# A change to a kernel

A Trainium2 kernel in raw Bass. Each change is traced through the code before it is run; then its result is given, and at the end why.

## The inputs

From the reference program:

~~~python
D_MODEL = 2048
BATCH = 1
SEQ = 256
DEPTH = 1
DEC_BATCH = 8
DEC_SEQ = 16
PAST_LEN = 256
CHUNK = 64
D_POOL = D_MODEL // 4
POOL_WINDOWS = (2, 4, 8, 16)
N_POOL_GROUPS = len(POOL_WINDOWS)
POOL_GROUP = D_POOL // N_POOL_GROUPS
POOL_HIST = max(POOL_WINDOWS) - 1
D_ATTN = D_MODEL - D_POOL
HEAD_DIM = 64
V_DIM = 2 * HEAD_DIM
N_HEADS = D_ATTN // V_DIM
ROT_DIM = HEAD_DIM // 4
ROPE_THETA = 500000.0
Q_BLOCK = 128
D_IN = D_POOL + 3 * D_ATTN
PEER_HEADS = 8
N_KEYS = 128
N_EXPERTS = N_KEYS * N_KEYS
D_KEY = 256
D_HALF = D_KEY // 2
PEER_TOPK = 16
PEER_BLOCK = 128
EPS = 1e-6
kernel_name = "hybrid_pool_diffattn_peer_stream_step"
_drawn_inputs = setup_inputs
def setup_inputs(seed: int = 0) -> dict:
    key = jax.random.key(seed)
    ks = jax.random.split(key, 24)
    f32 = jnp.float32
    nrm = lambda k, shp: jax.random.normal(k, shp, f32)
    return {
        "x_prompt": nrm(ks[0], (BATCH, SEQ, D_MODEL)),
        "x_sample": nrm(ks[1], (DEC_BATCH, DEC_SEQ, D_MODEL)),
        "cache_k": nrm(ks[2], (DEPTH, DEC_BATCH, PAST_LEN, N_HEADS, 2, HEAD_DIM)),
        "cache_v": nrm(ks[3], (DEPTH, DEC_BATCH, PAST_LEN, N_HEADS, V_DIM)),
        "state_pool": nrm(ks[4], (DEPTH, DEC_BATCH, POOL_HIST, D_POOL)),
        "norm1_g": 1.0 + 0.02 * nrm(ks[5], (DEPTH, D_MODEL)),
        "w_in": nrm(ks[6], (DEPTH, D_MODEL, D_IN)) * D_MODEL ** -0.5,
        "w_pool": nrm(ks[7], (DEPTH, N_POOL_GROUPS, POOL_GROUP, POOL_GROUP)) * POOL_GROUP ** -0.5,
        "pool_scale": 1.0 + 0.02 * nrm(ks[8], (DEPTH, D_POOL)),
        "q_norm_g": 1.0 + 0.02 * nrm(ks[9], (DEPTH, HEAD_DIM)),
        "k_norm_g": 1.0 + 0.02 * nrm(ks[10], (DEPTH, HEAD_DIM)),
        "lambda_q1": 0.1 * nrm(ks[11], (DEPTH, HEAD_DIM)),
        "lambda_k1": 0.1 * nrm(ks[12], (DEPTH, HEAD_DIM)),
        "lambda_q2": 0.1 * nrm(ks[13], (DEPTH, HEAD_DIM)),
        "lambda_k2": 0.1 * nrm(ks[14], (DEPTH, HEAD_DIM)),
        "subln_g": 1.0 + 0.02 * nrm(ks[15], (DEPTH, V_DIM)),
        "w_out": nrm(ks[16], (DEPTH, D_MODEL, D_MODEL)) * D_MODEL ** -0.5,
        "norm2_g": 1.0 + 0.02 * nrm(ks[17], (DEPTH, D_MODEL)),
        "w_pq": nrm(ks[18], (DEPTH, D_MODEL, PEER_HEADS * D_KEY)) * D_MODEL ** -0.5,
        "sub_keys": nrm(ks[19], (DEPTH, 2, N_KEYS, D_HALF)) * D_HALF ** -0.5,
        "u_tab": nrm(ks[20], (DEPTH, N_EXPERTS, D_MODEL)) * D_MODEL ** -0.5,
        "v_tab": nrm(ks[21], (DEPTH, N_EXPERTS, D_MODEL)) * PEER_HEADS ** -0.5,
    }
def setup_inputs(seed=0):
    import zlib
    import numpy as np
    out = dict(_drawn_inputs(seed))
    spreads = {}
    factors = {'pool_scale': 50.08, 'q_norm_g': 2.983, 'subln_g': 36.058, 'norm2_g': 19.117}
    for name, (base, spread) in spreads.items():
        noise = np.random.default_rng([zlib.crc32(name.encode()), seed]).standard_normal(out[name].shape)
        drawn = base * np.exp(spread * noise) if base else spread * noise
        out[name] = __import__('jax').numpy.asarray(drawn.astype(out[name].dtype))
    for name, factor in factors.items():
        out[name] = (out[name] * factor).astype(out[name].dtype)
    return out
~~~

## The kernel

This version passes the check below. Parts that the changes do not touch are left out, as marked.

~~~python
import math
from contextlib import ExitStack
import numpy as np
import concourse.bass as bass
from concourse import mybir
P = 128
D = 2048
KC = D // P
SEQ, DEC_B, DEC_S, PAST = 256, 8, 16, 256
NT = (SEQ + DEC_B * DEC_S) // P
T = NT * P
DPOOL, DATT, HEADS, HD, VD = 512, 1536, 12, 64, 128
NG = 3
HG = HEADS // NG
# ... lines 15 to 19 left out
QS = HD ** -0.5
NEG = -3.0e38
W = 512
KQ = 4
TB = 16
NTB = T // TB
N_WIN, N_WOUT, N_WPQ = 40, 16, 16
BASE_POOL = 36
BASE_WOUT = N_WIN
BASE_WPQ = BASE_WOUT + N_WOUT
BASE_U = BASE_WPQ + N_WPQ
BASE_V = BASE_U + P
N_PARTS = 18
U_ROUTE = NT * N_PARTS
# ... lines 34 to 39 stand in the diff
    c = np.zeros((P, C_END), np.float32)
    c[:, C_ID:C_ID + P] = np.eye(P, dtype=np.float32)
    c[:, C_IOTA:C_IOTA + P] = np.arange(P, dtype=np.float32)
    inv = np.float32(500000.0) ** (-np.arange(0, 16, 2, dtype=np.float32) / np.float32(16))
    pos = np.concatenate([np.arange(SEQ), PAST + np.arange(P) % DEC_S]).astype(np.float32)
    ang = (pos[:, None] * inv[None, :].astype(np.float32)).astype(np.float32)
    rope = np.stack([np.cos(ang), np.sin(ang)], 1).astype(np.float32)
    c[:, C_ROPE:C_PM] = rope.reshape(NT, P, 16).transpose(1, 0, 2).reshape(P, 48)
# ... lines 48 to 59 left out
def hybrid_layer(nc, I, O):
    F32, F32R, U32 = mybir.dt.float32, mybir.dt.float32r, mybir.dt.uint32
    ALU, ACT, AX = mybir.AluOpType, mybir.ActivationFunctionType, mybir.AxisListType
    ds = bass.ds
    ctx = ExitStack()
    with ctx:
# ... lines 66 to 69 left out
        def at(name, kb, shape, dt=F32):
            return nc.alloc_sbuf_tensor_at(name, shape, dt, offset=base + int(kb * KB))
        xTh = at("xT_hi", 0, [P, KC, T], F32R)
        xTl = at("xT_lo", 24, [P, KC, T], F32R)
        ringH = at("ring_hi", 48, [P, 2, D], F32R)
        ringL = at("ring_lo", 64, [P, 2, D], F32R)
        raw = at("raw", 80, [P, 2, D])
# ... lines 77 to 79 left out
        MX, WK = 101.5, 149.5
        mixTh = at("mixT_hi", MX, [P, KC, T], F32R)
        mixTl = at("mixT_lo", MX + 24, [P, KC, T], F32R)
        gqk = prm[:, 0:128].rearrange("p (c d) -> p c d", c=2)
        pscale = prm[:, 128:132]
        subg = prm[:, 132:133]
# ... lines 86 to 103 left out
        xin = at("x_tiles", WK, [P, NT, D])
        gbc = at("norm_gain", WK + 24, [P, D])
        junk = at("squares", WK + 32, [P, D])
        xs = at("x_normed", WK + 40, [P, 2, D])
        qk = at("qk", WK, [P, 2, NT, GW])
        vs = at("v_new", WK + 12, [P, NT, GW])
# ... lines 110 to 118 left out
        Ps = at("p_sample", WK + 50, [P, 384])
        Ms = at("combine", WK + 51.5, [P, P])
        wTs = at("wT_sample", WK + 52, [P, 3, P])
        qcur = at("q_blockdiag", WK + 53.5, [P, HG, 32])
# ... lines 123 to 135 stand in the diff
        keyT = at("keysT", MX + 30, [P, 2, P])
        keyr = at("keys_raw", MX + 31, [P, 2, P])
        rT = at("route_T", WK + 48, [P, 3, T])
        onesA = at("onehot_a", WK + 40, [P, 2, 4, P])
# ... lines 140 to 150 left out
        route = at("route", MX + 43, [P, NT, 3, PH * TOPK])
        bst = at("route_stats", WK + 54, [P, 2, PH])
        gsb = at("g_block", WK + 24, [P, 2, P, TB])
        uT = at("u_turned", MX + 24, [P, 2, D])
        aout = at("gelu_out", MX + 40, [P, 2, T])
        zero = at("zeros", WK + 55.5, [P, W])
        gt = at("g_tile", MX, [P, 2, NTB, 8 * TB])
        at_ = at("a_tile", MX + 24, [P, 2, 2, T])
        wt = at("w_tile", MX + 30, [P, 2, 2, T])
        psum = ctx.enter_context(nc.psum_tensor("banks", [P, 8, 512], F32))
        bank = [psum[:, i, :] for i in range(8)]
        pS = [psum[:, 1:3, 0:P], psum[:, 1:3, P:3 * P]]
        Gd = nc.dram_tensor("g_dense", (NTB, P, P * TB), F32, kind="Internal").ap()
        Ad = nc.dram_tensor("a_dense", (P, P, T), F32, kind="Internal").ap()
        names = {}
# ... lines 166 to 172 stand in the diff
        hi_done, lo_done, split_used = sem("hi_done"), sem("lo_done"), sem("split_used")
        n_rt, xs_ready, tr_ready, tr_hi, tr_free = (sem(x) for x in ("n_rt", "xs_ready", "tr_ready", "tr_hi", "tr_free"))
        n_sq = sem("n_sq")
        lam_a, lam_b, lam_c = sem("lam_sums"), sem("lam_exp"), sem("lam_ready")
        proj_ready, proj_free = sem("proj_ready"), sem("proj_free")
        q_sq, q_ss, q_rt, qk_ready = sem("q_sq"), sem("q_ss"), sem("q_rt"), sem("qk_ready")
        kv_stored = sem("kv_stored")
        sT, sTe = sem("s_T"), sem("s_Te")
        p_tr, p_qkT, p_S, p_mx, p_exp, p_W, p_WT, p_WTe, p_o, p_oe = (sem("p_" + x) for x in "tr qkT S mx exp W WT WTe o oe".split())
        kc_in = [sem("k_cache_in0"), sem("k_cache_in1")]
        vc_in = [sem("v_cache_in0"), sem("v_cache_in1")]
        s_q, s_kt, s_kTe, s_S, s_mx, s_exp, s_M, s_w, s_we, s_o, s_oe = (sem("s_" + x) for x in "q kt kTe S mx exp M w we o oe".split())
        o_sq, o_ss, o_rt, o_n, o_t, o_hi, o_lo = (sem("o_" + x) for x in "sq ss rt n t hi lo".split())
        pl_in, pl_zero, pl_tr, pl_up, pl_d, pl_mm, pl_hi, pl_lo = (sem("pl_" + x) for x in "in zero tr up d mm hi lo".split())
        pool_out = sem("pool_out")
        h_in, h_done = sem("h_in"), sem("h_done")
        key_in, key_tr, key_ev, qT_rdy, qT_ev, sc_rdy, sc_ev = (sem(x) for x in "key_in key_tr key_ev qT_rdy qT_ev sc_rdy sc_ev".split())
        cur_ready, cur_free, best_rdy, best_exp, rt_ready, rt_tr, rt_ev = (sem(x) for x in "cur_ready cur_free best_rdy best_exp rt_ready rt_tr rt_ev".split())
        ab_ready, g_mm, g_ev = sem("ab_ready"), sem("g_mm"), sem("g_ev")
        g_store = [sem("g_store0"), sem("g_store1")]
        u_turn, gelu_done = sem("u_turn"), sem("gelu_done")
        a_store = [sem("a_store0"), sem("a_store1")]
        a_in = [sem("a_in0"), sem("a_in1")]
        gg_in = [sem("gt_in0"), sem("gt_in1")]
        w_mult, wh_done, wl_done, z_done, acc_done, y_done = (sem(x) for x in "w_mult wh_done wl_done z_done acc_done y_done".split())
        y_out = sem("y_out")
        g_free, a_free = sem("g_free"), sem("a_free")
        pool_passed, dve_passed = sem("pool_passed"), sem("dve_passed")
        ident = cst[:, C_ID:C_ID + P]
        iota = cst[:, C_IOTA:C_IOTA + P]
        u_v = I["u_tab"][0].rearrange("(r i q) (a d) -> a i q r d", r=4, i=32, q=P, a=4)
        v_v = I["v_tab"][0].rearrange("(p q) d -> p q d", q=P)
        def wait_block(eng, t, blk, n_last):
            if t < NT - 1:
                eng.wait_ge(proj_ready, blk * 2 + (t + 1))
            else:
                eng.wait_ge(split_used, n_last + 3)
        block = ctx.enter_context(nc.Block())
        @block.sync
        def _(sp):
            def load(n, slot, parts, free):
                sp.wait_ge(free[0], free[1])
                for dst, src in parts:
                    sp.dma_start(dst, src).then_inc(raw_ready[slot], 16)
            def weight_step(n, slot, w, kq, cols):
                load(n, slot, [(raw[:, slot, k * W:(k + 1) * W], w[(kq * KQ + k) * P:(kq * KQ + k + 1) * P, cols])
                               for k in range(KQ)], (lo_done, n + 1))
            with sp.Fori(0, NG) as g:
                for s in range(12):
                    blk, kq = divmod(s, 4)
                    weight_step(g * 12 + s, s % 2, I["w_in"][0], kq, ds(g * GW + DPOOL + blk * DATT, W))
# ... lines 224 to 231 stand in the diff
                    n = nb * 4 + (BASE_WPQ + kq)
                    load(n, kq % 2, [(raw[32 * a:32 * a + 32, kq % 2, :].rearrange("p (b n) -> p b n", b=KQ),
                                      pq[a, :, kq * KQ:(kq + 1) * KQ, ds(nb * W, W)]) for a in range(4)], (lo_done, n + 1))
            with sp.Fori(0, P // 2) as mp:
                for k in range(2):
                    m = mp * 2 + k
                    load(m, k, [(raw[32 * a:32 * a + 32, k, :].rearrange("p (q r d) -> p q r d", r=4, q=1),
                                 u_v[a, :, ds(m, 1), :, :]) for a in range(4)], (u_turn, m + 1))
# ... lines 240 to 243 left out
            for dh in range(2):
                with sp.Fori(0, 8) as it:
                    for s in range(8):
                        v = it * 8 + (dh * 64 + s)
                        n = it * 8 + (dh * 64 + s + BASE_V)
                        slot = s % 2
                        if s % 4 == 0:
                            sp.wait_ge(w_mult, it * 8 + (dh * 64 + s + 4))
                            q16 = it * 2 + s // 4
                            sp.dma_start(gt[:, s // 4, :, :],
                                         Gd.rearrange("b p x -> p b x")[:, :, ds(q16 * P, P)]).then_inc(gg_in[s // 4], 16)
                        sp.wait_ge(w_mult, it * 8 + (dh * 64 + s + 7))
                        i2 = it * 16 + 2 * s
                        sp.dma_start(at_[:, slot, :, :], Ad[ds(i2, 2), :, :].rearrange("q p t -> p q t")).then_inc(a_in[slot], 16)
                        load(n, slot, [(raw[32 * a:32 * a + 32, slot, :].rearrange("p (q d) -> p q d", q=2),
                                        v_v[32 * a:32 * a + 32, ds(i2, 2), dh * 1024:(dh + 1) * 1024]) for a in range(4)],
                             (lo_done, n + 1))
            sp.wait_ge(y_done, 12)
            for t in range(2):
                sp.dma_start(O["y_prompt"][0, t * P:(t + 1) * P, :], hh[:, t, :]).then_inc(y_out, 16)
            sp.dma_start(O["y_sample"].rearrange("b s d -> (b s) d"), hh[:, 2, :]).then_inc(y_out, 16)
            sp.wait_ge(y_out, 48)
            sp.wait_ge(kv_stored, NG * 96)
            sp.wait_ge(pool_out, 16 * 9)
        @block.gpsimd
# ... lines 269 to 274 stand in the diff
            pool.wait_ge(tr_free, 12)
            with pool.Fori(0, NG) as g:
                for b in range(DEC_B):
                    j = b % 2
                    loop_wait(s_kt, g * 8 + (b + 1))
                    kv = I["cache_k"][0, b].rearrange("(c p) h m e -> p c (h m e)", p=P)
                    pool.dma_start(kc[:, j, :, :], kv[:, :, ds(g * GW, GW)]).then_inc(kc_in[j], 16)
                    loop_wait(s_o, g * 8 + (b + 1))
                    vv = I["cache_v"][0, b].rearrange("(c p) h e -> p c (h e)", p=P)
                    pool.dma_start(vc[:, j, :, :], vv[:, :, ds(g * GW, GW)]).then_inc(vc_in[j], 16)
                    if b == 1:
                        loop_wait(qk_ready, g * 2 + 2)
                        loop_wait(proj_free, g * 9 + (3 + 9))
# ... lines 288 to 291 left out
                        for t in range(2):
                            pool.dma_start(kp[t * P:(t + 1) * P, ds(g * GW, GW)], qk[:, 1, t, :]).then_inc(kv_stored, 16)
                            pool.dma_start(vp[t * P:(t + 1) * P, ds(g * GW, GW)], vs[:, t, :]).then_inc(kv_stored, 16)
                        pool.dma_start(ks[:, ds(g * GW, GW)], qk[:, 1, 2, :]).then_inc(kv_stored, 16)
                        pool.dma_start(vv[:, ds(g * GW, GW)], vs[:, 2, :]).then_inc(kv_stored, 16)
            pool.wait_ge(proj_free, 3 + 30)
            pool.dma_start(O["pool_prompt"][0, 0], ptok[P - HIST:P, 1, :]).then_inc(pool_out, 16)
            for b in range(DEC_B):
                pool.dma_start(O["pool_sample"][0, b], ptok[16 * b + 1:16 * b + 16, 2, :]).then_inc(pool_out, 16)
            def store_gelu(m, k):
                loop_wait(gelu_done, m + 3)
                pool.dma_start(Ad[ds(m, 1), :, :].rearrange("o p x -> (o p) x"), aout[:, k, :]).then_inc(a_store[k], 16)
# ... lines 304 to 310 left out
            with pool.Fori(0, NTB // 2) as it:
                for sl in range(2):
# ... lines 313 to 316 left out
                    pool.dma_start(Gd[ds(it * 2 + sl, 1), :, :].rearrange("o p x -> (o p) x"),
# ... lines 318 to 323 left out
        @block.scalar
        def _(act):
            A = nc.scalar.activation
            for one in (p_oe, s_kTe, s_exp, s_we, s_oe, rt_ev):
# ... lines 328 to 344 stand in the diff
                act.wait_ge(split_used, n + 1)
                A(ringH[:, slot, :], raw[:, slot, :], ACT.Copy).then_inc(hi_done, 1)
            def norm_part(p, src, ready):
                for t in range(NT):
# ... lines 349 to 351 left out
                A(rtx, ssx, ACT.Sqrt, scale=1.0 / D, bias=epsv).then_inc(n_rt, 1)
                for t in range(NT):
                    for q in range(4):
                        n = p * 12 + t * 4 + q
# ... lines 356 to 362 stand in the diff
            norm_part(0, xin, lambda t: (x_in[t], 16))
            for s in range(AHEAD):
                split_hi(s, s % 2)
            with act.Fori(0, NG) as g:
                def evac_block(blk, tiles=range(NT)):
                    dst = qk[:, blk, :, :] if blk < 2 else vs[:, :, :]
                    for t in tiles:
                        wait_block(act, t, g * 3 + blk, g * 12 + (4 * blk + 3))
                        A(dst[:, t, :], bank[t][:, :], ACT.Copy).then_inc(proj_free, 1)
                for s in range(AHEAD, 12):
                    split_hi(g * 12 + s, s % 2)
                    m = s // 4 - 1
                    if s in (4, 8):
                        evac_block(m)
                        act.wait_ge(proj_free, g * 9 + (3 + 3 * m + 3))
                        A(sq[:, m * 3 * GW:(m + 1) * 3 * GW], qk[:, m, :, :].rearrange("p b c -> p (b c)"), ACT.Square).then_inc(q_sq, 1)
                    if s in (5, 9):
                        act.wait_ge(q_ss, g * 2 + (m + 1))
                        A(rt48[:, 24 * m:24 * m + 24], ss48[:, 24 * m:24 * m + 24], ACT.Sqrt, scale=1.0 / HD, bias=epsv).then_inc(q_rt, 1)
# ... lines 382 to 414 left out
                for b in range(DEC_B):
# ... lines 416 to 430 left out
                    if b in (0, 2):
                        split_hi(g * 12 + (12 + b // 2), b // 2)
                    if b == 7:
                        split_hi(g * 12 + 14, 0)
# ... lines 435 to 438 left out
                A(sq[:, 0:D], oall[:, :, :].rearrange("p a b -> p (a b)"), ACT.Square).then_inc(o_sq, 1)
                act.wait_ge(o_ss, g + 1)
                A(ro16, so16, ACT.Sqrt, scale=1.0 / VD, bias=epsv).then_inc(o_rt, 1)
                for i in range(4):
                    act.wait_ge(o_t, g * 4 + (i + 1))
                    if i < 2:
                        A(mixTh[:, ds(g * 4 + (4 + 2 * i), 2), 0:SEQ], bank[3 + i][:, :].rearrange("p (h t) -> p h t", h=2),
                          ACT.Copy, scale=subg).then_inc(o_hi, 1)
                    else:
                        for b in range(4):
                            c0 = SEQ + 16 * (4 * (i - 2) + b)
                            last = A(mixTh[:, ds(g * 4 + 4, 4), c0:c0 + 16],
                                     bank[3 + i][:, b * P:(b + 1) * P].rearrange("p (h t) -> p h t", h=4)[:, :, 0:16],
                                     ACT.Copy, scale=subg)
                        last.then_inc(o_hi, 1)
                act.wait_ge(kv_stored, g * 96 + 96)
            for kq in range(AHEAD, 4):
                split_hi(BASE_POOL + kq, kq % 2)
            act.wait_ge(o_lo, 13)
            act.wait_ge(kv_stored, NG * 96)
            act.dma_start(hist[0:DEC_B * HIST, :], I["state_pool"][0].rearrange("b j c -> (b j) c")).then_inc(pl_in, 16)
            act.dma_start(wpl[:, :, :], I["w_pool"][0].rearrange("g c d -> c g d")).then_inc(pl_in, 16)
# ... lines 461 to 466 stand in the diff
            for gg in range(4):
                act.wait_ge(pl_tr, gg + 1)
                A(ub[:, gg, 16:272], bank[3 + gg][:, 0:256], ACT.Copy)
                A(ub[:, gg, 272:528].rearrange("p (b s) -> p b s", b=8)[:, :, 16:32],
                  bank[3 + gg][:, 256:384].rearrange("p (b s) -> p b s", b=8), ACT.Copy).then_inc(pl_up, 1)
            act.wait_ge(pl_tr, 5)
            for gg in range(4):
# ... lines 474 to 489 stand in the diff
            A(keyT[:, :, :].rearrange("p c k -> p (c k)"), bank[7][:, 0:256], ACT.Copy).then_inc(key_ev, 1)
            def score_evac(nb):
                for t in range(NT):
                    act.wait_ge(sc_rdy, nb * 3 + t + 1)
                    A(scores[:, t, nb * W:(nb + 1) * W], bank[4 + t][:, :], ACT.Copy).then_inc(sc_ev, 1)
            for nb in range(4):
                for kq in range(4):
                    split_hi(BASE_WPQ + nb * 4 + kq, kq % 2)
                    if kq == 1 and nb > 0:
                        score_evac(nb - 1)
                for sub in range(4):
                    if sub < 3:
                        act.wait_ge(qT_rdy, nb * 3 + sub + 1)
                    else:
                        act.wait_ge(split_used, BASE_WPQ + nb * 4 + 3 + 3)
                    A(qTk[:, sub, :], bank[sub][:, 0:T], ACT.Copy).then_inc(qT_ev, 1)
            score_evac(3)
            act.wait_ge(sc_ev, 12)
            def u_hi(m, k):
                act.wait_ge(u_turn, m + 3)
                act.wait_ge(split_used, m + (BASE_U + 1))
                A(ringH[:, k, :].rearrange("p (b r i) -> p r b i", b=KC, r=4),
                  uT[:, k, :].rearrange("p (r b i) -> p r b i", r=4, b=KC), ACT.Copy).then_inc(hi_done, 1)
            def gelu(m, k):
                act.wait_ge(split_used, m + (BASE_U + 3))
                act.wait_ge(a_free, m + 1)
                A(aout[:, k, :], bank[k][:, 0:T], ACT.Gelu_apprx_tanh).then_inc(gelu_done, 1)
            u_hi(0, 0)
            with act.Fori(0, NT) as t:
                act.wait_ge(cur_free, t + 1)
                A(sc[:, :, :].rearrange("p a b -> p (a b)"), scores[:, ds(t, 1), :].rearrange("p o x -> p (o x)"), ACT.Copy).then_inc(cur_ready, 1)
# ... lines 521 to 528 left out
            A(rT[:, :, :].rearrange("p a t -> p (a t)")[:, 0:2 * T].rearrange("p (c t) -> p c t", c=2),
              psum[:, 4:6, 0:T], ACT.Copy)
            A(rT[:, 2, :], bank[6][:, 0:T], ACT.Copy).then_inc(rt_ev, 1)
# ... lines 532 to 552 left out
            for dh in range(2):
                with act.Fori(0, 8) as it:
                    for s in range(8):
                        split_hi_v = it * 8 + (BASE_V + dh * 64 + s)
                        split_hi(split_hi_v, s % 2)
# ... lines 558 to 560 left out
        def _(dve):
# ... lines 562 to 572 left out
                V.tensor_scalar(tmp, tmp, -0.5, 1.5, ALU.mult, ALU.add)
                drain()
                V.tensor_tensor(r, r, tmp, ALU.mult)
                drain()
            for one in (o_lo, cur_free):
# ... lines 578 to 584 stand in the diff
            V.tensor_reduce(lamin[:, 0:2], xs[:, 1, 512:640].rearrange("p (m e) -> p m e", m=2), AX.X, ALU.add).then_inc(lam_a, 1)
            dve.wait_ge(lam_b, 1)
            V.tensor_tensor(lamv, lame[:, 0:1], lame[:, 1:2], ALU.subtract)
            drain()
# ... lines 589 to 594 left out
            def split_lo(n, slot):
                dve.wait_ge(hi_done, n + 1)
                V.tensor_tensor(ringL[:, slot, :], raw[:, slot, :], ringH[:, slot, :].bitcast(F32), ALU.subtract).then_inc(lo_done, 1)
            def norm_part(p, src, gain):
                dve.wait_ge(n_rt, p + 1)
                refined_rsqrt(rrx, rtx, ssx, nwt[:, 0:3], D)
                dve.wait_ge(*gain)
                def scaled(t):
                    if t == 2:
                        dve.wait_ge(tr_ready, p * 12 + 4)
                    if p == 0:
                        V.scalar_tensor_tensor(out=xs[:, t % 2, :], in0=src[:, t, :], scalar=rrx[:, t:t + 1], in1=gbc[:, :],
                                               op0=ALU.mult, op1=ALU.mult).then_inc(xs_ready, 1)
                    else:
                        for a in range(4):
                            last = V.scalar_tensor_tensor(
                                out=xs[:, t % 2, :].rearrange("p (b a j) -> p a b j", b=KC, a=4)[:, a, :, :],
                                in0=src[:, t, a * 512:(a + 1) * 512].rearrange("p (b j) -> p b j", b=KC), scalar=rrx[:, t:t + 1],
                                in1=gbc[:, a * 512:(a + 1) * 512].rearrange("p (b j) -> p b j", b=KC),
# ... lines 614 to 628 left out
            norm_part(0, xin, (g_in1, 16))
            dve.wait_ge(tr_free, 12)
            for s in range(AHEAD):
                split_lo(s, s % 2)
            with dve.Fori(0, NG) as g:
                rope = cst[:, C_ROPE:C_PM].rearrange("p (t c e) -> p t c e", t=NT, c=2)
# ... lines 635 to 702 left out
                for b in range(DEC_B):
# ... lines 704 to 714 left out
                    if b in (2, 4):
                        split_lo(g * 12 + (12 + b // 2 - 1), b // 2 - 1)
                    if b == 7:
                        split_lo(g * 12 + 14, 0)
                dve.wait_ge(o_sq, g + 1)
                V.tensor_reduce(so16, sq[:, 0:D].rearrange("p (a e) -> p a e", e=VD), AX.X, ALU.add).then_inc(o_ss, 1)
# ... lines 721 to 724 left out
                V.tensor_tensor(oall[:, :, :], oall[:, :, :], rn16.unsqueeze(2).broadcast_to([P, 16, VD]), ALU.mult).then_inc(o_n, 1)
                for i in range(4):
                    dve.wait_ge(o_hi, g * 4 + (i + 1))
                    if i < 2:
                        mh = mixTh[:, ds(g * 4 + (4 + 2 * i), 2), 0:SEQ]
                        ml = mixTl[:, ds(g * 4 + (4 + 2 * i), 2), 0:SEQ]
                        V.scalar_tensor_tensor(out=ml, in0=bank[3 + i][:, :].rearrange("p (h t) -> p h t", h=2), scalar=subg,
                                               in1=mh.bitcast(F32), op0=ALU.mult, op1=ALU.subtract).then_inc(o_lo, 1)
                    else:
                        for b in range(4):
                            c0 = SEQ + 16 * (4 * (i - 2) + b)
                            last = V.scalar_tensor_tensor(
                                out=mixTl[:, ds(g * 4 + 4, 4), c0:c0 + 16],
                                in0=bank[3 + i][:, b * P:(b + 1) * P].rearrange("p (h t) -> p h t", h=4)[:, :, 0:16], scalar=subg,
                                in1=mixTh[:, ds(g * 4 + 4, 4), c0:c0 + 16].bitcast(F32), op0=ALU.mult, op1=ALU.subtract)
# ... lines 740 to 750 stand in the diff
            for g in range(4):
                lo_c = 2 * w - 1
# ... lines 753 to 758 stand in the diff
                V.scalar_tensor_tensor(out=dT[:, g, 16:SEQ], in0=dsts[g][:, g, 32:272], scalar=wn, in1=ub[:, g, 32:272],
                                       op0=ALU.mult, op1=ALU.subtract)
                V.scalar_tensor_tensor(out=dT[:, g, SEQ:T].rearrange("p (b s) -> p b s", b=8),
                                       in0=dsts[g][:, g, 272:528].rearrange("p (b s) -> p b s", b=8)[:, :, 16:32], scalar=wn,
                                       in1=ub[:, g, 272:528].rearrange("p (b s) -> p b s", b=8)[:, :, 16:32],
                                       op0=ALU.mult, op1=ALU.subtract)
# ... lines 765 to 770 stand in the diff
                                       in1=mixTh[:, gg, :].bitcast(F32), op0=ALU.mult, op1=ALU.subtract).then_inc(pl_lo, 1)
            def add_residual(nb):
                for t in range(NT):
# ... lines 774 to 783 stand in the diff
            for s in range(16):
                split_lo(BASE_WPQ + s, s % 2)
            dve.drain().then_inc(u_turn, 2)
            def turn(m, k):
# ... lines 788 to 790 left out
            def u_lo(m, k):
                dve.wait_ge(hi_done, m + (BASE_U + 1))
                V.tensor_tensor(ringL[:, k, :].rearrange("p (b r i) -> p r b i", b=KC, r=4),
                                uT[:, k, :].rearrange("p (r b i) -> p r b i", r=4, b=KC),
                                ringH[:, k, :].bitcast(F32).rearrange("p (b r i) -> p r b i", b=KC, r=4), ALU.subtract).then_inc(lo_done, 1)
# ... lines 796 to 798 left out
            def route_index(t, c, part):
                if part == 0:
                    V.tensor_tensor(eqb[:, :, :, :], bhf[:, c].unsqueeze(3).broadcast_to(full),
                                    cst[:, C_IOTA:C_IOTA + 16].unsqueeze(1).unsqueeze(1).broadcast_to(full), ALU.is_equal)
                elif part == 1:
                    V.tensor_tensor(eqb[:, :, :, :], eqb[:, :, :, :], tfh[:, :, c:c + 1, :].broadcast_to(full), ALU.mult)
                else:
                    V.tensor_reduce(route[:, ds(t, 1), 1 + c, :].rearrange("p o (h k) -> p (o h) k", h=PH), eqb[:, :, :, :], AX.X, ALU.add)
            def routing_part(t, j):
# ... lines 808 to 814 left out
                elif j in (1, 4):
# ... lines 816 to 818 left out
                elif j == 2:
                    for i in range(16):
                        V.match_replace(sc[:, i, :], tv[:, i, 0:8], sc[:, i, :], NEG)
                elif j == 5:
                    V.tensor_copy(tf[:, :, :], ti[:, :, :]).then_inc(cur_free, 1)
                    V.tensor_tensor(cand[:, :, :].rearrange("p h (a b) -> p h a b", a=TOPK), tvh[:, :, 0, :].unsqueeze(3).broadcast_to(full),
                                    tvh[:, :, 1:2, :].broadcast_to(full), ALU.add)
                elif j in (6, 9):
# ... lines 827 to 829 left out
                elif j in (7, 10):
# ... lines 831 to 836 left out
                elif j == 11:
# ... lines 838 to 841 left out
                    V.tensor_tensor(bv[:, :, :], bv[:, :, :], bst[:, 0, :].unsqueeze(2).broadcast_to([P, PH, TOPK]), ALU.subtract).then_inc(best_rdy, 1)
# ... lines 843 to 845 left out
                else:
# ... lines 847 to 852 left out
                    V.tensor_tensor(route[:, ds(t, 1), 0, :].rearrange("p o (h k) -> p (o h) k", h=PH), bv[:, :, :],
                                    bst[:, 1, :].unsqueeze(2).broadcast_to([P, PH, TOPK]), ALU.mult).then_inc(rt_ready, 1)
# ... lines 855 to 891 left out
            for dh in range(2):
                with dve.Fori(0, 8) as it:
                    for s in range(8):
                        slot = s % 2
                        dve.wait_ge(a_in[slot], it * 64 + 16 * (dh * 32 + s // 2 + 1))
                        dve.wait_ge(gg_in[s // 4], it * 16 + 16 * (dh * 8 + 1))
                        V.tensor_tensor(wt[:, slot, :, :].rearrange("p q (b t) -> p q b t", t=TB),
                                        at_[:, slot, :, :].rearrange("p q (b t) -> p q b t", t=TB),
                                        gt[:, s // 4, :, :].rearrange("p b (q t) -> p q b t", q=8)[:, 2 * (s % 4):2 * (s % 4) + 2, :, :],
                                        ALU.mult).then_inc(w_mult, 1)
                        split_lo(it * 8 + (BASE_V + dh * 64 + s), slot)
                        dve.wait_ge(wh_done, it * 8 + (dh * 64 + s + 1))
                        V.tensor_tensor(xTl[:, 2 * slot:2 * slot + 2, :], wt[:, slot, :, :],
                                        xTh[:, 2 * slot:2 * slot + 2, :].bitcast(F32), ALU.subtract).then_inc(wl_done, 1)
                dve.wait_ge(acc_done, dh + 1)
                for t in range(NT):
                    for c in range(2):
                        ysl = hh[:, t, dh * 1024 + c * W:dh * 1024 + (c + 1) * W]
                        V.tensor_tensor(ysl, bank[2 * t + c][:, :], ysl, ALU.add).then_inc(y_done, 1)
        @block.tensor
        def _(pe):
            MM, TR = nc.tensor.matmul, nc.tensor.transpose
            for one in (p_WT, s_S, s_w):
                pe.sem_inc(one, 1)
            pe.sem_inc(split_used, 2)
# ... lines 917 to 923 stand in the diff
                    for q in range(4):
                        n = p * 12 + t * 4 + q
                        if n >= 4:
                            pe.wait_ge(tr_free, n - 3)
                        for i in range(4):
                            k = 4 * q + i
                            last = TR(bank[3 + q][:, i * P:(i + 1) * P], xs[:, t % 2, k * P:(k + 1) * P], ident)
                        last.then_inc(tr_ready, 1)
                pe.wait_ge(tr_free, p * 12 + 12)
            def three(out, h1, l1, h2, l2, first, last):
# ... lines 934 to 952 stand in the diff
                    weight_tile(n, slot, kq, t, xh, xl, free)
            norm_part(0)
            pe.sem_inc(proj_free, 3)
            for s in range(AHEAD):
                weight_step(s, s % 2, s, xTh, xTl, lambda t: (proj_free, t + 1))
            with pe.Fori(0, NG) as g:
                def w_in_tile(s, t):
                    weight_tile(g * 12 + s, s % 2, s % 4, t, xTh, xTl, lambda t: (proj_free, g * 9 + (s // 4 * 3 + t + 1)))
                for s in range(AHEAD, 12):
                    for t in range(NT - 1 if s == 11 else NT):
# ... lines 963 to 985 left out
                def p_values(m):
                    h, qt = divmod(m, 2)
# ... lines 988 to 1008 left out
                pe.wait_ge(o_lo, g * 4 + 1)
# ... lines 1010 to 1016 left out
                pe.wait_ge(proj_free, g * 9 + (3 + 7))
# ... lines 1018 to 1020 left out
                pe.wait_ge(proj_free, g * 9 + (3 + 9))
# ... lines 1022 to 1056 left out
                for t in range(NT):
                    w_in_tile(14, t)
                pe.wait_ge(o_n, g + 1)
                for i in range(4):
                    for j in range(4):
                        last = TR(bank[3 + i][:, j * P:(j + 1) * P], oall[:, 4 * i + j, :], ident)
# ... lines 1063 to 1070 stand in the diff
                last.then_inc(pl_tr, 1)
            pe.wait_ge(pl_in, 32)
            nh = DEC_B * HIST
# ... lines 1074 to 1087 stand in the diff
                last = TR(bank[7][:, c * P:(c + 1) * P], keyr[:, c, :], ident)
            last.then_inc(key_tr, 1)
            pe.wait_ge(key_ev, 1)
            def key_scores(nb):
                pe.wait_ge(qT_ev, nb * 4 + 4)
                if nb:
                    pe.wait_ge(sc_ev, nb * 3)
                for t in range(NT):
# ... lines 1096 to 1099 left out
            pe.wait_ge(h_done, 12)
            for nb in range(4):
                for kq in range(4):
                    n = BASE_WPQ + nb * 4 + kq
                    pe.wait_ge(lo_done, n + 3)
                    for sub in range(4):
                        if kq == 0 and nb:
                            pe.wait_ge(qT_ev, (nb - 1) * 4 + sub + 1)
                        for k in range(KQ):
                            c = slice(k * W + sub * P, k * W + (sub + 1) * P)
                            last = three(bank[sub][:, 0:T], ringH[:, kq % 2, c], ringL[:, kq % 2, c],
                                         xTh[:, kq * KQ + k, :], xTl[:, kq * KQ + k, :], kq == 0 and k == 0, kq == 3 and k == KQ - 1)
                        if sub == 3:
                            last.then_inc(split_used, 1)
                        elif kq == 3:
                            last.then_inc(qT_rdy, 1)
                    if kq == 0 and nb:
                        key_scores(nb - 1)
            key_scores(3)
            def u_step(m, k):
                pe.wait_ge(lo_done, m + (BASE_U + 3))
                pe.wait_ge(gelu_done, m + 1)
                for b in range(KC):
                    c = slice(b * P, (b + 1) * P)
                    last = three(bank[k][:, 0:T], ringH[:, k, c], ringL[:, k, c], xTh[:, b, :], xTl[:, b, :], b == 0, b == KC - 1)
                last.then_inc(split_used, 1)
# ... lines 1126 to 1152 left out
            for dh in range(2):
# ... lines 1154 to 1157 left out
                with pe.Fori(0, 8) as it:
                    for s in range(8):
                        slot = s % 2
# ... lines 1161 to 1169 left out
                        last.then_inc(split_used, 1)
# ... lines 1171 to 1196 left out
~~~

## The check

Each version is built for the chip and then run in the instruction-level simulator with its race detector on. The run must end, and the outputs must be finite and agree with the reference within bounds. A version can fail by a data race, a semaphore race, a deadlock, NaN or inf, wrong values, a read of memory that it has not written, or a refusal by the build. The simulator fills memory that was never written with NaN and refuses most reads of bytes that still belong to an earlier tile.

## Change 1, to the kernel above

~~~diff
--- before.py
+++ after.py
@@ -34,6 +34,7 @@
 U_DENSE = 4 * (NTB // 2)
 U_REST = P - U_ROUTE - U_DENSE
 AHEAD = 3
+W_OUT_ORDER = (1, 2, 3, 0)
 C_ID, C_IOTA, C_ROPE, C_PM, C_SM, C_SEL, C_CV, C_INV = 0, 128, 256, 304, 368, 608, 736, 738
 C_END = C_INV + 64 + 6
 def constants():
@@ -123,13 +124,13 @@
         qTs = at("qT_sample", WK + 54, [P, HG, P])
         kTn = at("kT_new", WK + 56, [P, HG, P])
         UP = 528
-        ub = at("pool_in", WK, [P, 4, UP])
-        sA = at("pool_a", WK + 8.25, [P, 4, UP])
-        sB = at("pool_b", WK + 16.5, [P, 4, UP])
-        dT = at("pool_d", WK + 24.75, [P, 4, T])
-        ptok = at("pool_tok", WK + 30.75, [P, NT, W])
-        hist = at("pool_hist", WK + 36.75, [P, W])
-        wpl = at("w_pool", WK + 38.75, [P, 4, P])
+        ub = at("pool_in", 6, [P, 4, UP])
+        sA = at("pool_a", 24, [P, 4, UP])
+        sB = at("pool_b", 32.25, [P, 4, UP])
+        dT = at("pool_d", 14.25, [P, 4, T])
+        ptok = at("pool_tok", 0, [P, NT, W])
+        hist = at("pool_hist", WK + 42, [P, W])
+        wpl = at("w_pool", WK + 44, [P, 4, P])
         hh = at("h", WK, [P, NT, D])
         scores = at("scores", MX, [P, NT, D])
         qTk = at("qT_keys", MX + 24, [P, 4, T])
@@ -166,7 +167,7 @@
         def sem(n):
             names[n] = ctx.enter_context(nc.semaphore(n))
             return names[n]
-        S_const = sem("s_const")
+        S_const, small_in = sem("s_const"), sem("small_in")
         x_in = [sem(f"x_in{i}") for i in range(NT)]
         g_in1, g_in2 = sem("gain1_in"), sem("gain2_in")
         raw_ready = [sem("raw_ready0"), sem("raw_ready1")]
@@ -224,8 +225,8 @@
             for kq in range(4):
                 weight_step(BASE_POOL + kq, kq % 2, I["w_in"][0], kq, ds(0, W))
             with sp.Fori(0, 4) as nb:
-                for kq in range(4):
-                    weight_step(nb * 4 + (BASE_WOUT + kq), kq % 2, I["w_out"][0], kq, ds(nb * W, W))
+                for i, kq in enumerate(W_OUT_ORDER):
+                    weight_step(nb * 4 + (BASE_WOUT + i), i % 2, I["w_out"][0], kq, ds(nb * W, W))
             pq = I["w_pq"][0].rearrange("(a b j) n -> a j b n", a=4, b=KC)
             with sp.Fori(0, 4) as nb:
                 for kq in range(4):
@@ -269,6 +270,12 @@
         def _(pool):
             pool.sem_inc(g_free, 2)
             pool.sem_inc(a_free, 2)
+            for m, nme in enumerate(("q_norm_g", "k_norm_g")):
+                pool.dma_start(gqk[:, m, :], I[nme].broadcast_to([P, HD])).then_inc(small_in, 16)
+            pool.dma_start(pscale, I["pool_scale"][0].rearrange("(g c) -> c g", c=P)).then_inc(small_in, 16)
+            pool.dma_start(subg, I["subln_g"].rearrange("o c -> c o")).then_inc(small_in, 16)
+            for m, nme in enumerate(("lambda_q1", "lambda_k1", "lambda_q2", "lambda_k2")):
+                pool.dma_start(xs[:, 1, m * HD:(m + 1) * HD], I[nme].broadcast_to([P, HD])).then_inc(small_in, 16)
             def loop_wait(sem, value, signal=pool_passed):
                 pool.wait_ge(sem, value)
                 pool.sem_inc(signal, 1)
@@ -328,17 +335,12 @@
                 act.sem_inc(one, 1)
             act.sem_inc(gelu_done, 2)
             act.sem_inc(g_ev, 2)
+            xp = [I["x_prompt"][0, 0:P, :], I["x_prompt"][0, P:2 * P, :], I["x_sample"].rearrange("b s d -> (b s) d")]
+            act.dma_start(xin[:, 0, :], xp[0]).then_inc(x_in[0], 16)
             act.dma_start(cst[:, :], I["cst"]).then_inc(S_const, 16)
-            for m, nme in enumerate(("q_norm_g", "k_norm_g")):
-                act.dma_start(gqk[:, m, :], I[nme].broadcast_to([P, HD])).then_inc(S_const, 16)
-            act.dma_start(pscale, I["pool_scale"][0].rearrange("(g c) -> c g", c=P)).then_inc(S_const, 16)
-            act.dma_start(subg, I["subln_g"].rearrange("o c -> c o")).then_inc(S_const, 16)
-            for m, nme in enumerate(("lambda_q1", "lambda_k1", "lambda_q2", "lambda_k2")):
-                act.dma_start(xs[:, 1, m * HD:(m + 1) * HD], I[nme].broadcast_to([P, HD])).then_inc(S_const, 16)
-            xp = [I["x_prompt"][0, 0:P, :], I["x_prompt"][0, P:2 * P, :], I["x_sample"].rearrange("b s d -> (b s) d")]
-            for t in range(NT):
+            act.dma_start(gbc[:, :], I["norm1_g"].broadcast_to([P, D])).then_inc(g_in1, 16)
+            for t in range(1, NT):
                 act.dma_start(xin[:, t, :], xp[t]).then_inc(x_in[t], 16)
-            act.dma_start(gbc[:, :], I["norm1_g"].broadcast_to([P, D])).then_inc(g_in1, 16)
             def split_hi(n, slot, src=None):
                 if src is None:
                     act.wait_ge(raw_ready[slot], n * 32 + (64 - 32 * (slot % 2)))
@@ -356,7 +358,8 @@
                         act.wait_ge(tr_ready, n + 1)
                         A(xTh[:, 4 * q:4 * q + 4, t * P:(t + 1) * P],
                           bank[3 + q][:, :].rearrange("p (k t) -> p k t", k=4), ACT.Copy).then_inc(tr_hi, 1)
-            act.wait_ge(S_const, 16 * 9)
+            act.wait_ge(S_const, 16)
+            act.wait_ge(small_in, 16 * 8)
             act.wait_ge(z_done, 1)
             act.wait_ge(lam_a, 1)
             A(lame, lamin[:, 0:2], ACT.Exp).then_inc(lam_b, 1)
@@ -461,6 +464,9 @@
             for t in range(NT):
                 wait_block(act, t, 9, BASE_POOL + 3)
                 A(ptok[:, t, :], bank[t][:, :], ACT.Copy).then_inc(proj_free, 1)
+            for t in range(NT):
+                act.dma_start(hh[:, t, :], xp[t]).then_inc(h_in, 16)
+            act.dma_start(gbc[:, :], I["norm2_g"].broadcast_to([P, D])).then_inc(g_in2, 16)
             split_hi(BASE_WOUT, 0)
             split_hi(BASE_WOUT + 1, 1)
             act.wait_ge(pl_zero, 1)
@@ -474,16 +480,14 @@
                 last = A(ub[:, gg, 272:528].rearrange("p (b s) -> p b s", b=8)[:, :, 1:16],
                          bank[7][:, gg * 120:(gg + 1) * 120].rearrange("p (b s) -> p b s", b=8), ACT.Copy)
             last.then_inc(pl_up, 1)
+            split_hi(BASE_WOUT + 2, 0)
+            split_hi(BASE_WOUT + 3, 1)
             for gg in range(4):
                 act.wait_ge(pl_mm, gg + 1)
                 A(mixTh[:, gg, :], bank[3 + gg][:, 0:T], ACT.Copy, scale=pscale[:, gg:gg + 1]).then_inc(pl_hi, 1)
-            act.wait_ge(pl_lo, 4)
+            for s in range(4, 16):
+                split_hi(BASE_WOUT + s, s % 2)
             act.wait_ge(pool_out, 16 * 9)
-            for t in range(NT):
-                act.dma_start(hh[:, t, :], xp[t]).then_inc(h_in, 16)
-            act.dma_start(gbc[:, :], I["norm2_g"].broadcast_to([P, D])).then_inc(g_in2, 16)
-            for s in range(2, 16):
-                split_hi(BASE_WOUT + s, s % 2)
             norm_part(1, hh, lambda t: (h_done, 10 + t))
             act.dma_start(keyr[:, :, :], I["sub_keys"][0].rearrange("c k d -> k c d")).then_inc(key_in, 16)
             act.wait_ge(key_tr, 1)
@@ -578,7 +582,8 @@
                 dve.sem_inc(one, 1)
             dve.sem_inc(lo_done, 2)
             V.memset(epsv, EPS).then_inc(z_done, 1)
-            dve.wait_ge(S_const, 16 * 9)
+            dve.wait_ge(S_const, 16)
+            dve.wait_ge(small_in, 16 * 8)
             lv = xs[:, 1, 0:4 * HD].rearrange("p (m c e) -> p m c e", m=2, c=2)
             V.tensor_tensor(xs[:, 1, 512:640].rearrange("p (m e) -> p m e", m=2), lv[:, :, 0, :], lv[:, :, 1, :], ALU.mult)
             drain()
@@ -740,11 +745,10 @@
                         last.then_inc(o_lo, 1)
             for kq in range(AHEAD, 4):
                 split_lo(BASE_POOL + kq, kq % 2)
-            dve.wait_ge(kv_stored, NG * 96)
-            dve.wait_ge(o_lo, 13)
-            V.memset(ub[:, :, :], 0.0).then_inc(pl_zero, 1)
             split_lo(BASE_WOUT, 0)
             split_lo(BASE_WOUT + 1, 1)
+            dve.wait_ge(split_used, BASE_POOL + 3 + 3)
+            V.memset(ub[:, :, :], 0.0).then_inc(pl_zero, 1)
             dve.wait_ge(pl_up, 5)
             src, w = ub, 1
             dsts = [sA, sB, sA, sB]
@@ -753,6 +757,8 @@
                 V.tensor_tensor(dsts[g][:, g:4, lo_c:UP], src[:, g:4, lo_c:UP], src[:, g:4, lo_c - w:UP - w], ALU.add)
                 drain()
                 src, w = dsts[g], 2 * w
+                if g == 1:
+                    split_lo(BASE_WOUT + 2, 0)
             inv = cst[:, C_INV:C_INV + 64].rearrange("p (g t) -> p g t", g=4)
             for g in range(4):
                 wn = 1.0 / 2 ** (g + 1)
@@ -765,6 +771,7 @@
                 V.tensor_tensor(dT[:, g, 0:16], dsts[g][:, g, 16:32], inv[:, g, :], ALU.mult)
                 drain()
                 V.tensor_tensor(dT[:, g, 0:16], dT[:, g, 0:16], ub[:, g, 16:32], ALU.subtract).then_inc(pl_d, 1)
+            split_lo(BASE_WOUT + 3, 1)
             for gg in range(4):
                 dve.wait_ge(pl_hi, gg + 1)
                 V.scalar_tensor_tensor(out=mixTl[:, gg, :], in0=bank[3 + gg][:, 0:T], scalar=pscale[:, gg:gg + 1],
@@ -774,10 +781,10 @@
                     wait_block(dve, t, 10 + nb, BASE_WOUT + 4 * nb + 3)
                     hs = hh[:, t, nb * W:(nb + 1) * W]
                     V.tensor_tensor(hs, bank[t][:, :], hs, ALU.add).then_inc(h_done, 1)
-            for s in range(2, 16):
+            dve.wait_ge(h_in, 48)
+            for s in range(4, 16):
                 split_lo(BASE_WOUT + s, s % 2)
                 if s % 4 == 0:
-                    dve.wait_ge(h_in, 48)
                     add_residual(s // 4 - 1)
             add_residual(3)
             norm_part(1, hh, (g_in2, 16))
@@ -917,7 +924,7 @@
             pe.sem_inc(s_o, 2)
             pe.sem_inc(s_kt, 2)
             pe.sem_inc(g_mm, 2)
-            pe.wait_ge(S_const, 16 * 9)
+            pe.wait_ge(S_const, 16)
             def norm_part(p):
                 for t in range(NT):
                     pe.wait_ge(xs_ready, p * 3 + t + 1)
@@ -934,19 +941,20 @@
                 MM(out, h1, h2, start=first, stop=False)
                 MM(out, h1, l2, start=False, stop=False)
                 return MM(out, l1, h2, start=False, stop=last)
-            def weight_tile(n, slot, kq, t, xh, xl, free):
+            def weight_tile(n, slot, kq, t, xh, xl, free, order=(0, 1, 2, 3)):
                 if t == 0:
                     pe.wait_ge(lo_done, n + 3)
-                if kq == 0:
+                begin, end = kq == order[0], kq == order[3]
+                if begin:
                     pe.wait_ge(*free(t))
                 for k in range(KQ):
                     c = slice(k * W, (k + 1) * W)
                     ts = slice(t * P, (t + 1) * P)
                     last = three(bank[t][:, :], xh[:, kq * KQ + k, ts], xl[:, kq * KQ + k, ts],
-                                 ringH[:, slot, c], ringL[:, slot, c], kq == 0 and k == 0, kq == 3 and k == KQ - 1)
+                                 ringH[:, slot, c], ringL[:, slot, c], begin and k == 0, end and k == KQ - 1)
                 if t == NT - 1:
                     last.then_inc(split_used, 1)
-                elif kq == 3:
+                elif end:
                     last.then_inc(proj_ready, 1)
             def weight_step(n, slot, kq, xh, xl, free):
                 for t in range(NT):
@@ -1063,8 +1071,13 @@
                     last.then_inc(o_t, 1)
             for kq in range(AHEAD, 4):
                 weight_step(BASE_POOL + kq, kq % 2, kq, xTh, xTl, lambda t: (proj_free, 27 + t + 1))
+            def w_out_tile(i, t):
+                nb, pos = divmod(i, 4)
+                weight_tile(BASE_WOUT + i, i % 2, W_OUT_ORDER[pos], t, mixTh, mixTl,
+                            lambda t: (h_done, (nb - 1) * 3 + t + 1) if nb else (proj_free, 30 + t + 1), W_OUT_ORDER)
             pe.wait_ge(o_lo, 13)
-            pe.wait_ge(proj_free, 3 + 30)
+            for t in range(NT):
+                w_out_tile(0, t)
             for gg in range(4):
                 for t in range(NT):
                     last = TR(bank[3 + gg][:, t * P:(t + 1) * P], ptok[:, t, gg * P:(gg + 1) * P], ident)
@@ -1074,14 +1087,18 @@
             for gg in range(4):
                 last = TR(bank[7][:, gg * nh:(gg + 1) * nh], hist[0:nh, gg * P:(gg + 1) * P], cst[0:nh, C_ID:C_ID + nh])
             last.then_inc(pl_tr, 1)
+            for t in range(NT):
+                w_out_tile(1, t)
+            w_out_tile(2, 0)
+            w_out_tile(2, 1)
             for gg in range(4):
                 pe.wait_ge(pl_d, gg + 1)
                 MM(bank[3 + gg][:, 0:T], wpl[:, gg, :], dT[:, gg, :], start=True, stop=True).then_inc(pl_mm, 1)
+            w_out_tile(2, 2)
             pe.wait_ge(pl_lo, 4)
-            for s in range(16):
-                nb, kq = divmod(s, 4)
-                weight_step(BASE_WOUT + s, s % 2, kq, mixTh, mixTl,
-                            lambda t, nb=nb: (h_done, (nb - 1) * 3 + t + 1) if nb else (proj_free, 30 + t + 1))
+            for i in range(3, 16):
+                for t in range(NT):
+                    w_out_tile(i, t)
             norm_part(1)
             pe.wait_ge(key_in, 16)
             for c in range(2):
~~~

### Trace

1. Hunks in order.
- `W_OUT_ORDER = (1, 2, 3, 0)` is new.
- Pool buffers move: `ptok` 0–6 KB, `ub` 6–14.25, `dT` 14.25–20.25 (over `xTh`, 0–24); `sA` 24–32.25, `sB` 32.25–40.5 (over `xTl`, 24–48); `hist` WK+42–44, `wpl` WK+44–46.
- `small_in` semaphore is added.
- SP loads `w_out` row blocks in the new order, slot `i % 2`.
- GpSimd takes eight small loads on `small_in`.
- ACT issues x tile 0, `cst`, `gbc`, then tiles 1 and 2.
- ACT's `S_const` wait is split in two.
- ACT loads `hh` and `gbc` right after the `ptok` evacuation.
- ACT's splits 42 and 43 move before the pool projection; the `pl_lo` wait goes, `pool_out` moves down.
- DVE's start wait is split; its `kv_stored` and `o_lo` waits go and `split_used` guards the memset; split 42 goes into the prefix loop, 43 after `pl_d`; `h_in` is waited before the loop.
- PE waits only on `cst`; `weight_tile` gets `order`; `w_out` tiles interleave with pool work.

2. Startup. GpSimd issues 2+1+1+4 = 8 loads, each adding 16 to `small_in`, and both waiters ask `16 * 8`. `S_const` now receives 16 only, and all three printed waits ask 16. Could PE read something not landed? Its first operands are `ident` (in `cst`) and `xs`, the latter behind `xs_ready`. The lambda rows sit in `xs[:, 1]`, which DVE overwrites in `norm_part(0)` only after its own `small_in` wait, and after it has consumed them. `gqk`, `pscale` and `subg` are read by ACT and DVE, both past 128. The loads are plain fp32 copies without cast or transpose, so a GpSimd queue is legal. `gbc` and `xin` keep their own semaphores, so the reorder is harmless.

3. `ptok` over `xTh`. One k row is 384 × 4 = 1536 B, so 6 KB is exactly k 0–3, read only by kq 0. The first write, t = 0, follows `proj_ready` ≥ 19, raised by kq 3, tile 0 of the pool block. Might step 36 still be reading k 0–3? ACT's earlier `split_hi(BASE_POOL + 3)` waits `split_used` ≥ 40, which is the initial 2 plus steps 0–37, so step 36 has finished. Tiles 1 and 2 of kq 3 read k 12–15, bytes from 18 KB up, away from `ptok`.

4. The other pool buffers. `dT` reaches k 13, which kq 3 does read, and `sA`/`sB` cover much of `xTl`. DVE waits `split_used` ≥ 42 before the memset; 2 + 40 steps (0–39) is 42, so all pool-block matmuls are complete. ACT's `ub` copies follow `pl_zero`; `sA`, `sB` and `dT` are DVE writes after that wait. The memset stays ahead of ACT's writes. DVE's dropped `o_lo` and `kv_stored` waits protected the WK region, which it no longer writes here.

5. `hist`, `wpl`, `hh`, `gbc`. The first two loads come after ACT's `o_lo` ≥ 13 (1 + 3 × 4) and `kv_stored` ≥ 288. Some attention buffers under these addresses are in left-out lines. The last `o_lo` follows DVE's own earlier work, ACT's `o_hi`, and PE's `o_t` transposes, so it trails the printed attention consumers; the output stores are covered by `kv_stored`. The `hh` loads follow the same waits, and the old pool tenants of WK 0–40 have left. `hist`/`wpl` share `xs[:, 0]`: DVE writes that in `norm_part(1)`, after `pl_hi`, which follows PE's `pl_mm` reads of `wpl`. `junk` at WK+32–40 stops short of `hist`.

6. Does the early `norm_part(1)` overwrite `ptok` while GpSimd stores it? ACT writes `xTh` there, after `act.wait_ge(pool_out, 16 * 9)`; the nine stores make 144. `dT` and the transposed `ptok` are read by PE ahead of the norm transposes that raise `tr_ready`. DVE's own `ub`/`sA`/`sB` reads precede its `xs_ready`, hence ACT's writes too.

7. Block order. SP pairs position i with kq `W_OUT_ORDER[i]`, n = 40 + 4nb + i, slot i % 2; PE has `divmod(i, 4)`, the same kq, n = 40 + i and slot. Position 0 (kq 1) gives `start`, position 3 (kq 0) gives `stop` and `proj_ready`. The default order leaves the earlier blocks as they were. kq 1, 2, 3 read mix rows 4–15, finished at `o_lo` 13. kq 0 reads rows 0–3, first at i = 3, after `pe.wait_ge(pl_lo, 4)`. ACT writes those rows while kq 3 is read, so there is no overlap.

8. Banks. `w_out` groups stay open in banks 0–2 while pool work uses 3–7; a first matmul clears written-bits only in its own bank, per the Trainium skill's PSUM page. i = 0 waits `proj_free` 31, 32, 33: 3 + 27 + the `ptok` copies, so ACT has left banks 0–2. Those copies also make `ptok` complete before the transposes, which replaces the removed `3 + 30` wait. Banks 3–6 were drained by `o_lo` 13. The projection rewrites them after `pl_d`, which follows `pl_up` 5, ACT's last read.

9. Is there a cycle of waits?
- ACT: splits 40 and 41 need `split_used` 41 and 42, met by steps 38 and 39. DVE does lows 40 and 41, then the memset. ACT had not reached `pl_zero` before those highs, so it is not blocked.
- PE: i = 0 needs `lo_done` 43 (2 + 41 lows), met by low 40; then transposes, `pl_tr` to 5; i = 1 needs 44, met by low 41.
- ACT finishes `pl_up` 5, then split 42 needs `split_used` 43, given by step 40; split 43 needs 44, given by step 41, which waits on nothing from `pl_up`.
- DVE starts after `pl_up`, meets split 42 (`hi_done` 43), goes on to all `pl_d`, then low 43.
- PE i = 2 needs `lo_done` 45, met by low 42; then `pl_d`, the projection, tile (2, 2). ACT answers `pl_mm`, DVE answers `pl_hi`, and `pl_lo` reaches 4.

SP's load 42 asks `lo_done` 43 and load 43 asks 44, so the raw slots are free.

10. Later steps. ACT split 44 needs `split_used` 45 (step 42, tile 2 incremented). DVE does low 44 and then `add_residual(0)`, which waits `proj_ready` 21, 22 and `split_used` 46 (2 + steps 0–43), all from i = 3. PE's i = 4 waits `h_done` 1–3 and `lo_done` 47, which low 44 provides before the residual. The middle i = 8 repeats with `h_done` 4–6. Last, i = 15 needs low 55, issued before `add_residual(3)`; `h_done` ends at 12. `h_in` 48 is met by three ungated loads.

11. Inside the prefix loop, the inserted `split_lo` at g = 1 touches only `raw`, `ringH` and `ringL`, after the drain; `src` and `w` are already updated. The ring slot 0 low write needs step 40's reads finished, and `hi_done` 43 follows ACT's `split_used` wait.

12. Forecast: no fault is expected. The riskiest new access is the pool scratch over live `xTh`/`xTl`, closed by `dve.wait_ge(split_used, BASE_POOL + 3 + 3)` and, at the other end, by the `pool_out` wait before `norm_part(1)`. Remaining doubt lies in left-out attention buffers under `hist`, `wpl` and `hh`. The change should pass.

Verdict before the run: it passes the check (chance of passing: 88 in 100).

### Result

The version passed the check.

## Why change 1 passed

A near version failed with a data race:

~~~text
RaceCondition: Single-core race (core 0)
WRITE(xT_hi_49) without proper synchronization with prior op READ(pool_tok_83) that updates pool_out to 16, but this WRITE only waited on pool_out >= 0. The prior op is SDMA packets on SWDGE queue 0 (qPoolDynamic) engines 0,1,2,3,4,5,6,7,8,9,10,11,12,13,14 (#66 on engine 0).
Prior Instruction I-1422 :  PL DMACopy wait:S[proj_free]>=33 out=[dt.float32@out_pool_prompt_set:[[512, 15], [1, 512]]] in=[dt.float32@pool_tok_83_set+174080:[[1536, 15], [1, 512]]] queue=qPoolDynamic mode=Copy oob_is_err=True cce_op=AluOpType.bypass single_packet=False ant_dge_precooked=False  update:S[pool_out]+=16
[cut]
~~~

From that version to this one (the hunks that bear on the fault; 6 others are left out):

~~~diff
--- before.py
+++ after.py
@@ -486,4 +488,5 @@
             for s in range(4, 16):
                 split_hi(BASE_WOUT + s, s % 2)
+            act.wait_ge(pool_out, 16 * 9)
             norm_part(1, hh, lambda t: (h_done, 10 + t))
             act.dma_start(keyr[:, :, :], I["sub_keys"][0].rearrange("c k d -> k c d")).then_inc(key_in, 16)
~~~

The place most easily broken is the reuse of `xTh`. `ptok` now sits at offset 0, and its 6 KB cover k rows 0–3 of `xTh`, which `norm_part(1)` rewrites for the second norm. GpSimd's stores to `pool_prompt` and `pool_sample` read `ptok` asynchronously. They are issued behind `pool.wait_ge(proj_free, 3 + 30)`, and only `pool_out` tells that they finished.

This version keeps `act.wait_ge(pool_out, 16 * 9)` directly before ACT's `norm_part(1, ...)`: 1 + 8 stores of 16 make 144.

The near version lacks that line. Its message names a WRITE of `xT_hi_49` against the READ of `pool_tok_83` by I-1422, the `pool_prompt` store, with "only waited on pool_out >= 0". The store reads bytes 2048–4096 of partitions 113–127, inside k rows 1–2, so the ACT copy with q = 0 is the likely writer; the message does not print it. The other six hunks between the two versions are not printed.

The deciding rule is in the message: a write needs proper synchronization with the prior read, here a wait for the full count of `pool_out`. The Trainium skill's DMA page agrees, since data are known to have moved only at the full increment.

At the other end, `dve.wait_ge(split_used, BASE_POOL + 3 + 3)` asks 42 = 2 + 40 steps, so the pool block's matmuls have finished with `xTh` and `xTl`.

The trace in hindsight. The forecast was right. Step 6 decided it: it asked whether `norm_part(1)` overwrites `ptok` during the stores and closed on the `pool_out` wait, 9 × 16 = 144, exactly the wait whose absence failed the near version. Steps 3 and 4 closed the entry side; 40, 42 and 19 recount correctly, as do the counts of steps 8 to 10.

Step 10 has one false word: "three ungated loads". The `hh` loads stand on ACT's queue behind `act.wait_ge(o_lo, 13)` and `act.wait_ge(kv_stored, NG * 96)`, as step 5 itself says; `h_in` 48 is still met.

Step 5 rested partly on left-out attention buffers under `hist`, `wpl` and `hh`. The simulator's pass settles that doubt for the simulator; a chip run is not run.

To carry over. When a buffer moves into the memory of another tensor, check that the tensor's next writer waits for every asynchronous DMA that still reads the buffer, at the full semaphore count, as well as for the compute readers.
